# A change to a kernel

A Trainium2 kernel in raw Bass. Each change is traced through the code before it is run; then its result is given, and at the end why.

## The inputs

From the reference program:

~~~python
D_MODEL = 1024
BATCH = 1
SEQ = 1024
DEPTH = 1
DEC_BATCH = 8
DEC_SEQ = 4
PAST_LEN = 1024
PAGE_SIZE = 128
HEAD_DIM = 64
A_HEADS = 8
A_KV_HEADS = 2
A_GROUP = A_HEADS // A_KV_HEADS
IDX_HEADS = 8
IDX_DIM = 64
TOPK_MAX = 256
B_HEADS = 4
N_GROUPS = 3
DILATED_GROUPS = ((128, 1), (512, 4), (2048, 16))
MEM_TOKENS = 256
MEM_HEADS = 4
D_FF = ((8 * D_MODEL // 3 + 255) // 256) * 256
ROPE_THETA = 10000.0
RMS_EPS = 1e-6
BLOCK_Q = 128
A_Q = A_HEADS * HEAD_DIM
A_KV = A_KV_HEADS * HEAD_DIM
IDX_Q = IDX_HEADS * IDX_DIM
B_W = B_HEADS * HEAD_DIM
MEM_W = MEM_HEADS * HEAD_DIM
IN_SPLITS = (A_Q, A_KV, A_KV, IDX_Q, IDX_DIM, IDX_HEADS) + (B_W,) * (3 * N_GROUPS) + (D_MODEL, D_MODEL)
D_IN = sum(IN_SPLITS)
SPLIT_OFFSETS = tuple(int(c) for c in np.cumsum(IN_SPLITS)[:-1])
ATTN_SCALE = HEAD_DIM ** -0.5
IDX_SCALE = (IDX_HEADS * IDX_DIM) ** -0.5
kernel_name = "hybrid_dsa_dilated_gated_decoder_step"
~~~

The reference program's inputs, by name, type and shape:

~~~text
x_prompt: float32 [1, 1024, 1024]
x_sample: float32 [8, 4, 1024]
mem_prompt: float32 [1, 256, 1024]
cache_attn_kv: float32 [1, 80, 128, 2, 2, 64]
cache_idx_k: float32 [1, 80, 128, 64]
cache_win1_kv: float32 [1, 8, 128, 2, 4, 64]
cache_win2_kv: float32 [1, 8, 512, 2, 4, 64]
cache_win3_kv: float32 [1, 8, 1024, 2, 4, 64]
cache_mem_kv: float32 [1, 8, 256, 2, 4, 64]
page_table: int32 [8, 8]
g_mix: float32 [1, 1024]
w_in: float32 [1, 1024, 5704]
w_br_a: float32 [1, 512, 1024]
w_br_b: float32 [1, 256, 1024]
w_out: float32 [1, 1024, 1024]
g_mem: float32 [1, 1024]
w_mem_q: float32 [1, 1024, 256]
w_mem_kv: float32 [1, 1024, 512]
w_mem_o: float32 [1, 256, 1024]
g_ffn: float32 [1, 1024]
w_ffn_in: float32 [1, 1024, 5632]
w_ffn_out: float32 [1, 2816, 1024]
g_final: float32 [1024]
~~~

## The kernel

This version passes the check below. Parts that the changes do not touch are left out, as marked.

~~~python
import numpy as np
import concourse.bass as bass
from concourse import mybir
from contextlib import ExitStack
F32 = mybir.dt.float32
F32R = mybir.dt.float32r
I32 = mybir.dt.int32
ALU = mybir.AluOpType
ACT = mybir.ActivationFunctionType
AX = mybir.AxisListType.X
P = 128
D = 1024
KC = D // P
SEQ = 1024
NT = SEQ // P
DB, DS = 8, 4
NS = DB * DS
T = SEQ + NS
TILES = NT + 1
TP = TILES * P
THIRD = T // 3
PAST, PAGE = 1024, 128
NPG = PAST // PAGE
HD = 64
AH, AKV = 8, 2
IH = 8
BH = 4
# ... lines 28 to 83 left out
def constants():
    c = {}
    c["ident"] = np.eye(P, dtype=np.float32)
    half = HD // 2
# ... lines 88 to 128 left out
def project_and_select(nc, d, sel, spare):
    ctx = ExitStack()
    with ctx:
# ... lines 132 to 140 left out
        ident = sb("ident1", [P, P])
# ... lines 142 to 169 left out
        probs = flat_rope[:, 512:1024]
# ... lines 171 to 173 left out
        logit_t = flat_qi[:, 2048:2048 + 3 * P].rearrange("p (g c) -> p g c", c=P)
# ... lines 175 to 206 left out
        s_row = sem("s_row")
# ... lines 208 to 218 left out
        s_max = sem("s_max")
# ... lines 220 to 311 left out
        with nc.Block() as block:
# ... lines 313 to 413 left out
            def _(act):
                def split_hi(n, j):
                    f = 2 * n + j
                    w = COLS[n][2]
                    act.wait_ge(s_raw[f % RAW], 16 * (f // RAW + 1))
                    if n >= 2:
                        act.wait_ge(s_z, FIRST_STEP[n - 1])
                    act.activation(w_hi[:, n % 2, 4 * j:4 * j + 4, 0:w], w_raw[:, f % RAW, :, 0:w], ACT.Copy).then_inc(s_whi, 1)
# ... lines 422 to 593 left out
            def _(pool):
                def split_lo(n, j):
                    f = 2 * n + j
                    w = COLS[n][2]
                    pool.wait_ge(s_whi, f + 1)
                    pool.tensor_tensor(w_lo[:, n % 2, 4 * j:4 * j + 4, 0:w], w_raw[:, f % RAW, :, 0:w],
                                       w_hi[:, n % 2, 4 * j:4 * j + 4, 0:w].bitcast(F32), ALU.subtract).then_inc(s_wlo, 1)
# ... lines 601 to 792 left out
            def _(pe):
# ... lines 794 to 850 left out
                def dot_pair(p):
# ... lines 852 to 856 left out
                    for c in range(0, n, 512):
                        w = min(512, n - c)
                        for e in range(2):
                            lo = e * HD
# ... lines 861 to 986 left out
def attend_window(nc, d, m_in, w_raw):
    ctx = ExitStack()
    with ctx:
        sb, ps, sem = alloc(nc, ctx)
        ident = sb("ident2", [P, P])
# ... lines 992 to 995 left out
        probs = sb("probs", [P, 3, 1024])
        probs_t = sb("probs_t", [P, 2, 1024])
        p_s = ps("p_s", [P, 2, 1024])
        p_t = ps("p_t", [P, 2, 512])
        p_o = ps("p_o", [P, 512])
        p_x = ps("p_x", [P, 512])
# ... lines 1002 to 1008 left out
        s_exp = sem("w_exp")
# ... lines 1010 to 1025 left out
        with nc.Block() as block:
# ... lines 1027 to 1110 left out
            def _(pe):
# ... lines 1112 to 1118 left out
                def logits(j):
# ... lines 1120 to 1124 left out
                    for h in range(BH):
                        lo = (h % 2) * HD
# ... lines 1127 to 1201 left out
def attend_sparse(nc, d, sel, oa, kv_pages):
    ctx = ExitStack()
    with ctx:
        sb, ps, sem = alloc(nc, ctx)
        ident = sb("ident_a", [P, P])
# ... lines 1207 to 1226 left out
        p_s = ps("pa_s", [P, 2, 512])
        p_o = ps("pa_o", [P, 2, 512])
        p_m = ps("pa_m", [P, 2, 512])
        p_t = ps("pa_t", [P, 2, 512])
# ... lines 1231 to 1237 left out
        s_row = [sem(f"a_row{u}") for u in range(2)]
        s_v = [sem(f"a_v{u}") for u in range(2)]
# ... lines 1240 to 1247 left out
        s_exp = sem("a_exp")
# ... lines 1249 to 1259 left out
        with nc.Block() as block:
            @block.sync
            def _(sp):
                def load_tile(i):
# ... lines 1264 to 1266 left out
                    queries = rows[:, 0:512].rearrange("p (h e) -> p h e", h=AH)
# ... lines 1268 to 1361 left out
            def _(dve):
                done = [0]
                def take(t):
# ... lines 1365 to 1385 left out
                    if kind == "q":
                        lo = q_st[HD:P, i % 3, 4 * c:4 * c + 4, :]
# ... lines 1388 to 1514 left out
def attend_sample_a(nc, d, sel, oa, ob, kv_pages, spare):
    ctx = ExitStack()
    with ctx:
        sb, ps, sem = alloc(nc, ctx)
        ident = sb("ident3", [P, P])
# ... lines 1520 to 1522 left out
        low = sb("low", [P, NT, 2, BH])
# ... lines 1524 to 1530 left out
        k_t = sb("k_t", [P, 2, PAST])
# ... lines 1532 to 1536 left out
        probs = sb("probs3", [P, 9 * P])
# ... lines 1538 to 1541 left out
        p_x = ps("p_x3", [P, 2, 512])
        p_s = ps("p_s3", [P, 2, 512])
        p_n = ps("p_n3", [P, 512])
        p_o = ps("p_o3", [P, 512])
        p_t = ps("p_t3", [P, 2, 512])
# ... lines 1547 to 1550 left out
        s_q = sem("b_q")
# ... lines 1552 to 1562 left out
        s_kt = sem("b_kt")
        s_ktev = sem("b_ktev")
        s_qk = sem("b_qk")
        s_sm = sem("b_sm")
        s_exp = sem("b_exp")
# ... lines 1568 to 1575 left out
        s_olo = sem("b_olo")
        s_obs = sem("b_obs")
        with nc.Block() as block:
# ... lines 1579 to 1603 left out
            def _(act):
# ... lines 1605 to 1610 left out
                for b in range(DB):
# ... lines 1612 to 1615 left out
                    if b % 4 == 3:
                        u = b // 4
                        act.wait_ge(s_sm, u + 1)
                        act.activation(probs[:, 0:NKS], probs[:, 0:NKS], ACT.Exp, scale=-1.0, bias=st[:, u, 0:1],
                                       accum_out=st[:, u, 1:2]).then_inc(s_exp, 1)
# ... lines 1621 to 1625 left out
                for i in range(NT):
                    act.wait_ge(s_ct, i + 1)
                    act.activation(ob[0][:, :, i * P:(i + 1) * P], p_t[:, i % 2, 0:256].rearrange("p (a c) -> p a c", a=2), ACT.Copy).then_inc(s_chi, 1)
                act.wait_ge(s_ot, 1)
                act.activation(oa[0][:, :, SEQ:T], p_n[:, 0:4 * NS].rearrange("p (a c) -> p a c", a=4), ACT.Copy).then_inc(s_ohi, 1)
            @block.gpsimd
            def _(pool):
                pool.memset(v_new[:, :], 0.0).then_inc(s_pad, 1)
                pool.memset(probs[:, NKS:9 * P], 0.0).then_inc(s_pad, 1)
            @block.vector
            def _(dve):
# ... lines 1637 to 1642 left out
                dve.wait_ge(s_q, 48)
# ... lines 1644 to 1664 left out
                def soft(u):
# ... lines 1666 to 1670 left out
                    dve.tensor_reduce(st[:, u, 0:1], probs[:, 0:NKS], AX, ALU.min).then_inc(s_sm, 1)
                def out(u):
                    dve.wait_ge(s_exp, u + 1)
# ... lines 1674 to 1692 left out
                for i in range(NT):
                    dve.wait_ge(s_chi, i + 1)
                    dve.tensor_tensor(ob[1][:, :, i * P:(i + 1) * P], p_t[:, i % 2, 0:256].rearrange("p (a c) -> p a c", a=2),
                                      ob[0][:, :, i * P:(i + 1) * P].bitcast(F32), ALU.subtract).then_inc(s_clo, 1)
# ... lines 1697 to 1702 left out
            def _(pe):
                pe.wait_ge(s_const, 48)
                pe.wait_ge(s_q, 48)
# ... lines 1706 to 1709 left out
                pe.transpose(p_x[:, 1, 0:NS], k_new[:, :], ident[0:NS, 0:NS]).then_inc(s_qt, 1)
                def kv_of(b):
                    return kv_pages[:, b, :, :] if b < PAGED else kv_late[:, b - PAGED, :, :]
                def turn_keys(b):
                    if b >= PAGED:
                        pe.wait_ge(s_kv[b - PAGED], 16 * NPG)
                    if b:
                        pe.wait_ge(s_ktev, b)
# ... lines 1718 to 1721 left out
                    t.then_inc(s_kt, 1)
                def values(u):
                    for c in range(3):
                        pe.wait_ge(s_exp, u + 1)
# ... lines 1726 to 1742 left out
                for b in range(DB):
# ... lines 1744 to 1753 left out
                    pe.wait_ge(s_ktev, b + 1)
# ... lines 1755 to 1778 left out
def mem_project(nc, d, km_t, vm, m_in, w_raw):
    ctx = ExitStack()
    with ctx:
        sb, ps, sem = alloc(nc, ctx)
        ident = sb("ident5", [P, P])
# ... lines 1784 to 1793 left out
        s_hi = sem("m_hi_s")
        s_lo = sem("m_lo_s")
# ... lines 1796 to 1799 left out
        s_kt = sem("m_kt")
        s_ktev = sem("m_ktev")
        s_out = sem("m_out")
        with nc.Block() as block:
# ... lines 1804 to 1812 left out
            def _(act):
# ... lines 1814 to 1818 left out
                a.then_inc(s_hi, 1)
# ... lines 1820 to 1823 left out
                act.wait_ge(s_kt, 1)
                act.activation(km_t[:, :, :].rearrange("p c k -> p (c k)"), p_k[:, :], ACT.Copy).then_inc(s_ktev, 1)
            @block.vector
            def _(dve):
                for u in range(2):
                    dve.wait_ge(s_whi, u + 1)
                    dve.tensor_tensor(w_lo[:, 4 * u:4 * u + 4, :], w_raw[:, 4 * u:4 * u + 4, :], w_hi[:, 4 * u:4 * u + 4, :].bitcast(F32), ALU.subtract).then_inc(s_wlo, 1)
                dve.wait_ge(s_hi, 1)
# ... lines 1832 to 1834 left out
                a.then_inc(s_lo, 1)
            @block.tensor
            def _(pe):
# ... lines 1838 to 1842 left out
                pe.wait_ge(s_lo, 1)
# ... lines 1844 to 1853 left out
                t.then_inc(s_kt, 1)
class InverseRoot:
    def __init__(self, name, sem, inv, p_sum, p_inv, ones, ident, st):
        self.inv, self.p_sum, self.p_inv, self.ones, self.ident, self.st = inv, p_sum, p_inv, ones, ident, st
        self.s_sum, self.s_mean, self.s_root, self.s_col, self.s_wide, self.s_inv = (sem(f"{name}_{x}") for x in ("sum", "mn", "root", "col", "wide", "inv"))
# ... lines 1859 to 1863 left out
    def tensor_wide(self, pe):
        pe.wait_ge(self.s_col, 1)
        for i in range(TILES):
            r = NS if i == NT else P
            if i == NT:
                pe.wait_ge(self.s_inv, 1)
# ... lines 1870 to 1884 left out
    def scalar_wide(self, act):
        for c in range(3):
            w = min(512, T - 512 * c)
            act.wait_ge(self.s_wide, c + 1)
            act.activation(self.inv[:, 512 * c:512 * c + w], self.p_inv[c % 2][:, 0:w], ACT.Copy).then_inc(self.s_inv, 1)
def merge(nc, d, oa, ob, h_t, n, inv, w_first, gains):
    ctx = ExitStack()
    with ctx:
        sb, ps, sem = alloc(nc, ctx)
        ident = sb("ident6", [P, P])
# ... lines 1895 to 1903 left out
        p_x = ps("p_x6", [P, 2, 512])
# ... lines 1905 to 1927 left out
        with nc.Block() as block:
            @block.sync
            def _(sp):
                sp.dma_start(ident[:, :], d["ident"]).then_inc(s_const, 16)
                def load_w(m):
# ... lines 1933 to 1935 left out
                    if m < KC:
                        cols = slice(m * P, (m + 1) * P)
                        sp.dma_start(w_raw[:, m % 2, 0:4, :], d["w_br_a"][0, :, cols].rearrange("(k p) c -> p k c", p=P)).then_inc(s_w[m % 2], 16)
                        sp.dma_start(w_raw[:, m % 2, 4:6, :], d["w_br_b"][0, :, cols].rearrange("(k p) c -> p k c", p=P)).then_inc(s_w[m % 2], 16)
                    else:
                        cols = slice((m - KC) * P, (m - KC + 1) * P)
# ... lines 1942 to 1955 left out
                for s in range(NBR):
# ... lines 1957 to 1959 left out
                    elif s % 2 and 2 <= (s + 1) // 2 < TILES:
# ... lines 1961 to 1973 left out
            def _(act):
                def split_hi(m):
                    act.wait_ge(s_w[m % 2], 32 * (m // 2 + 1))
                    if m >= 2:
                        act.wait_ge(s_y, 3 * (m - 1))
                    k = 6 if m < KC else KC
                    act.activation(w_hi[:, m % 2, 0:k, :], w_raw[:, m % 2, 0:k, :], ACT.Copy).then_inc(s_whi, 1)
                def take_x(i):
                    r = NS if i == NT else P
                    act.wait_ge(s_xt, i + 1)
                    act.activation(h_t[:, 0:4, i * P:i * P + r], p_x[:, 0, :].rearrange("p (k c) -> p k c", c=P)[:, :, 0:r], ACT.Copy).then_inc(s_xa, 1)
                split_hi(0)
                split_hi(1)
                for s, (m, t) in enumerate(steps):
# ... lines 1988 to 2002 left out
                    if t == 2 and m + 2 < 2 * KC:
                        split_hi(m + 2)
# ... lines 2005 to 2014 left out
            def _(dve):
                def split_lo(m):
                    dve.wait_ge(s_whi, m + 1)
                    k = 6 if m < KC else KC
                    dve.tensor_tensor(w_lo[:, m % 2, 0:k, :], w_raw[:, m % 2, 0:k, :], w_hi[:, m % 2, 0:k, :].bitcast(F32), ALU.subtract).then_inc(s_wlo, 1)
                def y_low(s):
                    m, t = steps[s]
                    dve.wait_ge(s_yhi, s + 1)
                    dve.tensor_tensor(n[1][:, m, t * THIRD:(t + 1) * THIRD], prod[:, s % 2, 0, :],
                                      n[0][:, m, t * THIRD:(t + 1) * THIRD].bitcast(F32), ALU.subtract).then_inc(s_ylo, 1)
                def take_x(i):
                    r = NS if i == NT else P
                    dve.wait_ge(s_xt, i + 1)
                    dve.tensor_copy(h_t[:, 4:8, i * P:i * P + r], p_x[:, 1, :].rearrange("p (k c) -> p k c", c=P)[:, :, 0:r]).then_inc(s_xd, 1)
                split_lo(0)
                split_lo(1)
                for s, (m, t) in enumerate(steps):
# ... lines 2032 to 2050 left out
                    if t == 2 and m + 2 < 2 * KC:
                        split_lo(m + 2)
            @block.tensor
            def _(pe):
                pe.wait_ge(s_const, 16)
                def turn_x(i):
# ... lines 2057 to 2061 left out
                    for k in range(KC):
                        x = pe.transpose(p_x[:, k // 4, k % 4 * P:k % 4 * P + r], x_in[i % 2][0:r, k * P:(k + 1) * P], ident[0:r, 0:r])
                    x.then_inc(s_xt, 1)
                for s, (m, t) in enumerate(steps):
# ... lines 2066 to 2075 left out
                    c = slice(t * THIRD, (t + 1) * THIRD)
# ... lines 2077 to 2085 left out
def attend_mem(nc, d, km_t, vm, h_t, n, inv_in, inv_out, w_first, gains):
    ctx = ExitStack()
    with ctx:
        sb, ps, sem = alloc(nc, ctx)
        ident = sb("ident7", [P, P])
# ... lines 2091 to 2094 left out
        qm_t = sb("qm_t", [P, 2, T])
        om = [sb(f"om_{x}", [P, 2, T], F32R) for x in ("hi", "lo")]
        probs = sb("probs7", [P, 2, D])
        probs_t = sb("probs_t7", [P, 2, D])
        om_row = sb("om_row", [P, 2, 256])
        top = sb("top7", [P, 2, BH])
        den = sb("den7", [P, 4, BH])
        rden = sb("rden7", [P, 2, BH])
        k_in = sb("k_in7", [P, 2, 2, 256])
        v_s = sb("v_s7", [P, DB, 2, 256])
        k_t = sb("k_t7", [P, 2, 512])
        q_bd = sb("q_bd7", [P, 2, P])
        logit_t = sb("logit_t7", [P, 2, P])
        probs_s = sb("probs_s7", [P, 256])
        probs_st = sb("probs_st7", [P, 2, P])
        st = sb("st7", [P, 4])
        acc = inv_out
        sq = probs_t[:, :, :].rearrange("p a b -> p (a b)")[:, 0:T].rearrange("p (a c) -> p a c", a=3)
        p_s = ps("p_s7", [P, 4, 512])
        p_t = ps("p_t7", [P, 2, 512])
        p_o = ps("p_o7", [P, 512])
        p_x = ps("p_x7", [P, 512])
# ... lines 2117 to 2120 left out
        s_q = sem("f_q")
        s_qev = sem("f_qev")
        s_pad = sem("f_pad")
        s_bd = sem("f_bd")
        s_k = [sem(f"f_k{u}") for u in range(2)]
        s_v = sem("f_v")
        s_kt = sem("f_kt")
        s_ktev = sem("f_ktev")
        s_g = sem("f_g")
        s_gev = sem("f_gev")
        s_r = sem("f_r")
        s_smax = sem("f_smax")
        s_snm = sem("f_snm")
        s_se = sem("f_se")
        s_srd = sem("f_srd")
        s_spn = sem("f_spn")
        s_spt = sem("f_spt")
        s_sptev = sem("f_sptev")
        s_spv = sem("f_spv")
        s_shi = sem("f_shi")
        s_slo = sem("f_slo")
        s_qk = sem("f_qk")
        s_max = sem("f_max")
        s_nm = sem("f_nm")
        s_exp = sem("f_exp")
# ... lines 2146 to 2150 left out
        s_row = sem("f_row")
        s_ot = sem("f_ot")
        s_ohi = sem("f_ohi")
        s_olo = sem("f_olo")
        s_y = sem("f_y")
        s_h = sem("f_h")
        s_sq = sem("f_sq")
        s_acc = sem("f_acc")
        s_hi = sem("f_hi")
        s_lo = sem("f_lo")
        s_nhi = sem("f_nhi")
        s_nlo = sem("f_nlo")
# ... lines 2163 to 2168 stand in the diff
            @block.sync
            def _(sp):
                sp.dma_start(ident[:, :], d["ident"]).then_inc(s_const, 16)
                sp.dma_start(ones[:, :], d["ones"][:, 0:2]).then_inc(s_const, 16)
                for b in range(DB):
                    if b >= 2:
                        sp.wait_ge(s_kt, b - 1)
                    src = d["cache_mem_kv"][b].rearrange("(a p) c -> p a c", p=P)
                    sp.dma_start(k_in[:, b % 2, :, :], src[:, :, 0:256]).then_inc(s_k[b % 2], 16)
                    sp.dma_start(v_s[:, b, :, :], src[:, :, 256:512]).then_inc(s_v, 16)
# ... lines 2179 to 2184 left out
                    sp.dma_start(w_first[:, D * e:D * e + D].rearrange("p (k c) -> p k c", k=KC), win[:, :, DFF * e:DFF * e + P]).then_inc(s_first, 16)
                sp.wait_ge(s_first, 32)
            @block.scalar
            def _(act):
                def split_hi(f):
                    u = f % 2
                    if f >= 2:
# ... lines 2192 to 2207 stand in the diff
                    act.wait_ge(s_kt, b + 1)
                    if b >= 2:
                        act.wait_ge(s_g, b - 1)
                    act.activation(k_t[:, b % 2, :], p_t[:, b % 2, :], ACT.Copy).then_inc(s_ktev, 1)
                act.wait_ge(s_g, DB)
# ... lines 2213 to 2218 stand in the diff
                        act.wait_ge(s_pt, i + 1)
                        if i >= 2:
                            act.wait_ge(s_pv, i - 1)
                        act.activation(probs_t[:, i % 2, 0:512], p_t[:, 0, :], ACT.Copy).then_inc(s_ptA, 1)
                    i = it - 1
                    if 0 <= i < NT:
                        act.wait_ge(s_nm, i + 1)
                        if i >= 2:
                            act.wait_ge(s_pt, i - 1)
                        for h in range(BH):
# ... lines 2229 to 2248 stand in the diff
                    h = h_t[:, m, x]
                    act.activation(n[0][:, m, x], h, ACT.Copy, scale=gains[:, 1, m:m + 1]).then_inc(s_nhi, 1)
                    if m == 0:
                        act.activation(acc[:, x], h, ACT.Square).then_inc(s_sq, 1)
                    else:
                        c = s - t - 1
                        if c >= 3:
# ... lines 2256 to 2258 left out
            def _(pool):
                pool.memset(q_bd[:, :, :], 0.0).then_inc(s_pad, 1)
# ... lines 2261 to 2266 left out
                        pool.wait_ge(s_acc, done)
                    a = acc[:, t * THIRD:(t + 1) * THIRD]
                    pool.tensor_tensor(a, a, sq[:, done % 3, :], ALU.add).then_inc(s_acc, 1)
                    done += 1
            @block.vector
            def _(dve):
                def split_lo(f):
# ... lines 2274 to 2315 stand in the diff
                        dve.wait_ge(s_pv, i + 1)
                        dve.reciprocal(den[:, i % 4, :], den[:, i % 4, :]).then_inc(s_rd, 1)
                        dve.wait_ge(s_rd, i + 1)
                        if i >= 2:
                            dve.wait_ge(s_ot, i - 1)
                        dve.tensor_tensor(om_row[:, i % 2, :].rearrange("p (h e) -> p h e", h=BH), p_o[:, 0:256].rearrange("p (h e) -> p h e", h=BH),
                                          den[:, i % 4, :].unsqueeze(2).broadcast_to([P, BH, HD]), ALU.mult).then_inc(s_row, 1)
                    i = it - 2
                    if 0 <= i < NT:
                        dve.wait_ge(s_pt, i + 1)
                        if i >= 2:
                            dve.wait_ge(s_pv, i - 1)
                        dve.tensor_copy(probs_t[:, i % 2, 512:1024], p_t[:, 1, :]).then_inc(s_ptD, 1)
                    i = it
                    if i < NT:
                        dve.wait_ge(s_qk, i + 1)
                        if i >= 2:
                            dve.wait_ge(s_exp, i - 1)
                        dve.tensor_reduce(rden[:, i % 2, :].rearrange("p (a c) -> p c a", a=2),
# ... lines 2335 to 2340 stand in the diff
                        dve.tensor_tensor(om[1][:, :, i * P:(i + 1) * P], p_x[:, 0:256].rearrange("p (a c) -> p a c", a=2),
                                          om[0][:, :, i * P:(i + 1) * P].bitcast(F32), ALU.subtract).then_inc(s_olo, 1)
                def next_low(s):
                    m, t = outs[s]
                    x = slice(t * THIRD, (t + 1) * THIRD)
# ... lines 2346 to 2360 stand in the diff
                    dve.tensor_tensor(h, h, p_s[:, s % 4, 0:THIRD], ALU.add).then_inc(s_h, 1)
                    if 0 < s <= KC:
# ... lines 2363 to 2415 stand in the diff
                            lo = h % 2 * HD
                            m = pe.matmul(p_s[:, i % 2 * 2 + h % 2, h // 2 * 256:h // 2 * 256 + 256], qm_t[lo:lo + HD, h // 2, i * P:(i + 1) * P],
                                          km_t[lo:lo + HD, h // 2, :], start=True, stop=True)
                        m.then_inc(s_qk, 1)
                    i = it - 3
                    if 0 <= i < NT:
                        pe.wait_ge(s_row, i + 1)
# ... lines 2423 to 2429 stand in the diff
                    i = it - 1
                    if 0 <= i < NT:
                        pe.wait_ge(s_exp, i + 1)
                        if i:
                            pe.wait_ge(s_ptA, i)
                            pe.wait_ge(s_ptD, i)
                        for c in range(8):
                            m = pe.transpose(p_t[:, c // 4, c % 4 * P:(c % 4 + 1) * P], probs[:, i % 2, c * P:(c + 1) * P], ident[:, :])
                        m.then_inc(s_pt, 1)
                    i = it - 2
                    if 0 <= i < NT:
                        pe.wait_ge(s_ptA, i + 1)
# ... lines 2442 to 2472 stand in the diff
                        for p, (a, b) in enumerate(((w_hi, om[0]), (w_hi, om[1]), (w_lo, om[0]))):
                            y = pe.matmul(p_s[:, s % 4, 0:THIRD], a[:, w], b[:, k, x], start=(k == 0 and p == 0), stop=(k == 1 and p == 2))
                    y.then_inc(s_y, 1)
def feed_forward(nc, d, h_t, n, inv, w_first, gains):
    ctx = ExitStack()
    with ctx:
        sb, ps, sem = alloc(nc, ctx)
        ident = sb("ident8", [P, P])
# ... lines 2481 to 2496 left out
        root = InverseRoot("g_r", sem, inv, p_y[:, 0, :], [p_y[:, 1, :], p_y[:, 0, :]], ones, ident, sb("root8", [P, 3, TILES]))
# ... lines 2498 to 2500 left out
        s_half = [sem(f"g_half{x}") for x in ("hi", "lo")]
# ... lines 2502 to 2505 left out
        s_ghi, s_glo, s_ohi, s_olo = sem("g_ghi"), sem("g_glo"), sem("g_ohi"), sem("g_olo")
# ... lines 2507 to 2513 left out
        s_t, s_sq, s_mean, s_root, s_inv, s_n = sem("g_t"), sem("g_sq"), sem("g_mean"), sem("g_root"), sem("g_inv"), sem("g_n")
# ... lines 2515 to 2537 left out
        with nc.Block() as block:
            @block.sync
            def _(sp):
                win = d["w_ffn_in"][0].rearrange("(k p) c -> p k c", p=P)
                def load(j, u, slot):
# ... lines 2543 to 2548 left out
                    if u:
                        for v in range(2):
                            if not pair_is(j, 0):
                                sp.wait_ge(s_ohi, 2 * j - 1 + v)
                                sp.wait_ge(s_olo, 2 * j - 1 + v)
# ... lines 2554 to 2557 left out
                sp.wait_ge(s_olo, 2 * PAIRS)
# ... lines 2559 to 2566 left out
            def _(act):
# ... lines 2568 to 2584 left out
                def step(j, u, slot):
# ... lines 2586 to 2590 left out
                    for t in range(3):
# ... lines 2592 to 2594 left out
                        act.activation(a_hi[:, slot, t, :], prod[:, (u + t) % 2, :], ACT.Copy).then_inc(s_ahi, 1)
                split_gate(0, 0)
                root.scalar_root(act)
                root.scalar_wide(act)
# ... lines 2599 to 2608 left out
            def _(dve):
                def split_first():
                    dve.wait_ge(s_half[0], 1)
                    dve.tensor_tensor(g_lo[:, 0, 0, :], g_raw[0][:, 0, :], g_hi[:, 0, 0, :].bitcast(F32), ALU.subtract).then_inc(s_half[1], 1)
                    dve.wait_ge(s_ghi, 1)
                    dve.tensor_tensor(g_lo[:, 0, 1, :], g_raw[0][:, 1, :], g_hi[:, 0, 1, :].bitcast(F32), ALU.subtract).then_inc(s_glo, 1)
                def late_low(m, t):
                    x = slice(t * THIRD, (t + 1) * THIRD)
                    dve.scalar_tensor_tensor(out=n[1][:, m, x], in0=h_t[:, m, x], scalar=gains[:, 1, m:m + 1], in1=n[0][:, m, x].bitcast(F32),
                                             op0=ALU.mult, op1=ALU.subtract).then_inc(s_low, 1)
                def split_gate(f, u):
                    dve.wait_ge(s_ghi, f + 1)
                    dve.tensor_tensor(g_lo[:, u, :, :], g_raw[u][:, :, :], g_hi[:, u, :, :].bitcast(F32), ALU.subtract).then_inc(s_glo, 1)
                def split_out(j):
                    for u in range(2):
                        dve.wait_ge(s_ohi, 2 * j + u + 1)
                        dve.tensor_tensor(o_lo[:, u, :], o_raw[:, u, :], o_hi[:, u, :].bitcast(F32), ALU.subtract).then_inc(s_olo, 1)
# ... lines 2626 to 2632 left out
                def step(j, u, slot):
# ... lines 2634 to 2638 left out
                    for t in range(3):
                        x = slice(t * THIRD, (t + 1) * THIRD)
# ... lines 2641 to 2654 left out
                        dve.tensor_tensor(a_lo[:, slot, t, :], prod[:, (u + t) % 2, :], a_hi[:, slot, t, :].bitcast(F32), ALU.subtract).then_inc(s_alo, 1)
# ... lines 2656 to 2661 left out
                root.vector(dve)
                dve.wait_ge(root.s_inv, 3)
# ... lines 2664 to 2668 left out
                def out_row(i):
                    r = NS if i == NT else P
                    dve.wait_ge(s_root, i + 1)
                    dve.reciprocal(stat[0:r, i, 3:4], stat[0:r, i, 2:3]).then_inc(s_inv, 1)
                    dve.wait_ge(s_inv, i + 1)
# ... lines 2674 to 2687 left out
            def _(pe):
                def gate_up(j, u):
                    f = 2 * j + u
                    if first(j, u):
                        for half in s_half:
                            pe.wait_ge(half, 1)
# ... lines 2694 to 2696 left out
                    for t in range(3):
                        if not first(j, u):
                            pe.wait_ge(s_up, 3 * f + t - 2)
                        elif t:
                            pe.wait_ge(s_low, KC * t)
                        for e in range(2):
# ... lines 2703 to 2705 left out
                            for k in range(KC):
                                w = slice(k * P, (k + 1) * P)
# ... lines 2708 to 2711 left out
                        if first(j, u) and t == 0:
                            pe.wait_ge(s_id, 32)
                            root.tensor_sum(pe)
                        if first(j, u) and t == 1:
                            root.tensor_wide(pe)
                def out(j, parity, order):
                    pe.wait_ge(s_ohi, 2 * j + 2)
                    pe.wait_ge(s_olo, 2 * j + 2)
                    pe.wait_ge(s_alo, 6 * j + 6)
                    for q, (m, t) in enumerate(order):
                        if not (pair_is(j, 0) and q < 2):
                            pe.wait_ge(s_h, OUTS * j + q - 1)
                        w = slice(m * P, (m + 1) * P)
# ... lines 2725 to 2740 left out
                def step(j, u, slot):
                    gate_up(j, u)
                    if u == 0 and not pair_is(j, 0):
                        out(j - 1, 1 - slot, each)
                steps(pe, step)
                out(PAIRS - 1, (PAIRS - 1) % 2, last)
def run_phases(nc, d):
    with ExitStack() as outer:
        def on(stack, name, shape, dt=F32, side="left"):
            return stack.enter_context(nc.sbuf_tensor(name, shape, dt, side=side))
        with ExitStack() as mixers:
            with ExitStack() as choice:
# ... lines 2753 to 2755 left out
                inv_ffn = on(outer, "inv_ffn", [P, T])
# ... lines 2757 to 2763 left out
                oa = [on(mixers, f"oa_{x}", [P, 4, T], F32R) for x in ("hi", "lo")]
                kv_pages = on(choice, "kv_pages", [P, PAGED, NPG, 2 * P], side="right")
                attend_sparse(nc, d, sel, oa, kv_pages)
                ob = [on(mixers, f"ob_{x}", [P, 2, T], F32R) for x in ("hi", "lo")]
# ... lines 2768 to 2835 left out
~~~

## The check

Each version is built for the chip and then run in the instruction-level simulator with its race detector on. The run must end, and the outputs must be finite and agree with the reference within bounds. A version can fail by a data race, a semaphore race, a deadlock, NaN or inf, wrong values, a read of memory that it has not written, or a refusal by the build. The simulator fills memory that was never written with NaN and refuses most reads of bytes that still belong to an earlier tile.

## Change 1, to the kernel above

~~~diff
--- before.py
+++ after.py
@@ -2163,6 +2163,9 @@
         s_first = sem("f_first")
         root = InverseRoot("f_n", sem, inv_in, p_x, [p_t[:, 0, :], p_t[:, 1, :]], ones, ident, sb("root7", [P, 3, TILES]))
         NQ = 6
+        THIRDS = (2, 0, 1)
+        MEM_FROM = 3
+        ready = [-(-(t + 1) * THIRD // P) for t in range(2)] + [NT]
         outs = [(m, t) for t in range(3) for m in range(KC)]
         LAST = NT + 4
         with nc.Block() as block:
@@ -2192,16 +2195,16 @@
                         act.wait_ge(s_w[u], 16)
                         act.wait_ge(s_q, NQ)
                     act.activation(w_hi[:, D * u:D * u + D], w_raw[:, D * u:D * u + D], ACT.Copy).then_inc(s_whi, 1)
-                def high(t):
-                    x = slice(t * THIRD, (t + 1) * THIRD)
+                def high(j):
+                    x = slice(THIRDS[j] * THIRD, (THIRDS[j] + 1) * THIRD)
                     for k in range(KC):
-                        if t == 0 and k == 4:
+                        if j == 0 and k == 4:
                             split_hi(1)
                         act.activation(n[0][:, k, x], h_t[:, k, x], ACT.Copy, scale=gains[:, 0, k:k + 1]).then_inc(s_hi, 1)
                 split_hi(0)
                 high(0)
+                high(1)
                 root.scalar_root(act)
-                high(1)
                 root.scalar_wide(act)
                 high(2)
                 for b in range(DB):
@@ -2213,6 +2216,16 @@
                 act.activation(logit_t[:, :, :], p_x[:, 0:256].rearrange("p (a c) -> p a c", a=2), ACT.Copy).then_inc(s_gev, 1)
                 act.wait_ge(s_snm, 1)
                 act.activation(probs_s[:, :], p_x[:, 256:512], ACT.Exp, scale=ATT_SCALE, bias=st[:, 1:2], accum_out=st[:, 2:3]).then_inc(s_se, 1)
+                def sample_weights():
+                    act.wait_ge(s_spt, 1)
+                    act.activation(probs_st[:, :, :], p_x[:, 0:256].rearrange("p (a c) -> p a c", a=2), ACT.Copy).then_inc(s_sptev, 1)
+                def sample_rows():
+                    act.wait_ge(s_spv, 1)
+                    for c in range(2):
+                        for half in range(2):
+                            r = HD * half
+                            e = act.activation(om[0][r:r + HD, c, SEQ:T], p_o[r:r + HD, c * P + 2 * c + half:(c + 1) * P:BH], ACT.Copy)
+                    e.then_inc(s_shi, 1)
                 for it in range(LAST):
                     i = it - 2
                     if 0 <= i < NT:
@@ -2229,20 +2242,16 @@
                             e = act.activation(probs[:, i % 2, h * 256:(h + 1) * 256], p_s[:, i % 2 * 2 + h % 2, h // 2 * 256:h // 2 * 256 + 256], ACT.Exp,
                                                scale=ATT_SCALE, bias=top[:, i % 2, h:h + 1], accum_out=den[:, i % 4, h:h + 1])
                         e.then_inc(s_exp, 1)
+                    if it == 1:
+                        sample_weights()
+                    if it == 2:
+                        sample_rows()
+                    if it in (4, 6):
+                        split_hi(it // 2)
                     i = it - 3
                     if 0 <= i < NT:
                         act.wait_ge(s_ot, i + 1)
                         act.activation(om[0][:, :, i * P:(i + 1) * P], p_x[:, 0:256].rearrange("p (a c) -> p a c", a=2), ACT.Copy).then_inc(s_ohi, 1)
-                split_hi(2)
-                split_hi(3)
-                act.wait_ge(s_spt, 1)
-                act.activation(probs_st[:, :, :], p_x[:, 0:256].rearrange("p (a c) -> p a c", a=2), ACT.Copy).then_inc(s_sptev, 1)
-                act.wait_ge(s_spv, 1)
-                for c in range(2):
-                    for half in range(2):
-                        r = HD * half
-                        e = act.activation(om[0][r:r + HD, c, SEQ:T], p_o[r:r + HD, c * P + 2 * c + half:(c + 1) * P:BH], ACT.Copy)
-                e.then_inc(s_shi, 1)
                 for s, (m, t) in enumerate(outs):
                     act.wait_ge(s_h, s + 1)
                     x = slice(t * THIRD, (t + 1) * THIRD)
@@ -2274,42 +2283,53 @@
                     u = f % 2
                     dve.wait_ge(s_whi, f + 1)
                     dve.tensor_tensor(w_lo[:, D * u:D * u + D], w_raw[:, D * u:D * u + D], w_hi[:, D * u:D * u + D].bitcast(F32), ALU.subtract).then_inc(s_wlo, 1)
-                def low(t):
-                    x = slice(t * THIRD, (t + 1) * THIRD)
+                def low(j):
+                    x = slice(THIRDS[j] * THIRD, (THIRDS[j] + 1) * THIRD)
                     for k in range(KC):
-                        if t == 0 and k == 4:
+                        if j == 0 and k == 4:
                             split_lo(1)
-                        dve.wait_ge(s_hi, t * KC + k + 1)
+                        dve.wait_ge(s_hi, j * KC + k + 1)
                         dve.scalar_tensor_tensor(out=n[1][:, k, x], in0=h_t[:, k, x], scalar=gains[:, 0, k:k + 1], in1=n[0][:, k, x].bitcast(F32),
                                                  op0=ALU.mult, op1=ALU.subtract).then_inc(s_lo, 1)
                 def queries(s):
-                    t, c = s // 2, s % 2
+                    t, c = THIRDS[s // 2], s % 2
                     x = slice(t * THIRD, (t + 1) * THIRD)
                     dve.wait_ge(s_q, s + 1)
                     dve.wait_ge(root.s_inv, 3)
                     dve.tensor_tensor(qm_t[:, c, x], p_s[:, s % 4, 0:THIRD], inv_in[:, x], ALU.mult).then_inc(s_qev, 1)
                 split_lo(0)
                 low(0)
+                low(1)
                 root.vector(dve)
-                low(1)
-                low(2)
-                for s in range(NQ):
-                    queries(s)
+                queries(0)
+                queries(1)
                 dve.wait_ge(s_pad, 1)
-                dve.wait_ge(s_qev, NQ)
+                dve.wait_ge(s_qev, 2)
                 for c in range(2):
                     for half in range(2):
                         r = HD * half
                         e = dve.tensor_copy(q_bd[r:r + HD, c, 2 * c + half:P:BH], qm_t[r:r + HD, c, SEQ:T])
                 e.then_inc(s_bd, 1)
+                low(2)
+                for s in range(2, NQ - 1):
+                    queries(s)
                 dve.wait_ge(s_r, 1)
                 dve.tensor_reduce(st[:, 0:1], p_x[:, 256:512], AX, ALU.max).then_inc(s_smax, 1)
                 dve.wait_ge(s_smax, 1)
                 dve.tensor_scalar(st[:, 1:2], st[:, 0:1], -ATT_SCALE, None, ALU.mult).then_inc(s_snm, 1)
+                queries(NQ - 1)
                 dve.wait_ge(s_se, 1)
                 dve.reciprocal(st[:, 3:4], st[:, 2:3]).then_inc(s_srd, 1)
                 dve.wait_ge(s_srd, 1)
                 dve.tensor_scalar(probs_s[:, :], probs_s[:, :], st[:, 3:4], None, ALU.mult).then_inc(s_spn, 1)
+                def sample_low():
+                    dve.wait_ge(s_shi, 1)
+                    for c in range(2):
+                        for half in range(2):
+                            r = HD * half
+                            e = dve.tensor_tensor(om[1][r:r + HD, c, SEQ:T], p_o[r:r + HD, c * P + 2 * c + half:(c + 1) * P:BH],
+                                                  om[0][r:r + HD, c, SEQ:T].bitcast(F32), ALU.subtract)
+                    e.then_inc(s_slo, 1)
                 for it in range(LAST):
                     i = it - 3
                     if 0 <= i < NT:
@@ -2335,6 +2355,10 @@
                                           p_s[:, i % 2 * 2:i % 2 * 2 + 2, :].rearrange("p a (c k) -> p a c k", c=2), AX, ALU.max).then_inc(s_max, 1)
                         dve.wait_ge(s_max, i + 1)
                         dve.tensor_scalar(top[:, i % 2, :], rden[:, i % 2, :], -ATT_SCALE, None, ALU.mult).then_inc(s_nm, 1)
+                    if it == 2:
+                        sample_low()
+                    if it in (4, 6):
+                        split_lo(it // 2)
                     i = it - 3
                     if 0 <= i < NT:
                         dve.wait_ge(s_ohi, i + 1)
@@ -2346,15 +2370,6 @@
                     dve.wait_ge(s_nhi, s + 1)
                     dve.scalar_tensor_tensor(out=n[1][:, m, x], in0=h_t[:, m, x], scalar=gains[:, 1, m:m + 1], in1=n[0][:, m, x].bitcast(F32),
                                              op0=ALU.mult, op1=ALU.subtract).then_inc(s_nlo, 1)
-                split_lo(2)
-                split_lo(3)
-                dve.wait_ge(s_shi, 1)
-                for c in range(2):
-                    for half in range(2):
-                        r = HD * half
-                        e = dve.tensor_tensor(om[1][r:r + HD, c, SEQ:T], p_o[r:r + HD, c * P + 2 * c + half:(c + 1) * P:BH],
-                                              om[0][r:r + HD, c, SEQ:T].bitcast(F32), ALU.subtract)
-                e.then_inc(s_slo, 1)
                 for s, (m, t) in enumerate(outs):
                     h = h_t[:, m, t * THIRD:(t + 1) * THIRD]
                     dve.wait_ge(s_y, s + 1)
@@ -2363,53 +2378,78 @@
                         next_low(s - 1)
             @block.tensor
             def _(pe):
+                def turn_mem(b):
+                    pe.wait_ge(s_k[b % 2], 16 * (b // 2 + 1))
+                    if b >= 2:
+                        pe.wait_ge(s_ktev, b - 1)
+                    else:
+                        pe.wait_ge(root.s_inv, 3)
+                    for a in range(2):
+                        for c in range(2):
+                            x = pe.transpose(p_t[:, b % 2, (2 * a + c) * P:(2 * a + c + 1) * P], k_in[:, b % 2, a, c * P:(c + 1) * P], ident[:, :])
+                    x.then_inc(s_kt, 1)
+                def dot_mem(b):
+                    if b == 0:
+                        pe.wait_ge(s_bd, 1)
+                    pe.wait_ge(s_ktev, b + 1)
+                    for a in range(2):
+                        for c in range(2):
+                            x = pe.matmul(p_x[:, a * P + 16 * b:a * P + 16 * b + 16], k_t[:, b % 2, (2 * a + c) * P:(2 * a + c + 1) * P],
+                                          q_bd[:, c, 16 * b:16 * b + 16], start=(c == 0), stop=(c == 1))
+                    x.then_inc(s_g, 1)
+                def turn_mem_logits():
+                    pe.wait_ge(s_gev, 1)
+                    for a in range(2):
+                        x = pe.transpose(p_x[:, 256 + a * P:256 + (a + 1) * P], logit_t[:, a, :], ident[:, :])
+                    x.then_inc(s_r, 1)
+                def turn_mem_weights():
+                    pe.wait_ge(s_spn, 1)
+                    for a in range(2):
+                        x = pe.transpose(p_x[:, a * P:(a + 1) * P], probs_s[:, a * P:(a + 1) * P], ident[:, :])
+                    x.then_inc(s_spt, 1)
+                def mem_values():
+                    pe.wait_ge(s_sptev, 1)
+                    pe.wait_ge(s_v, 16 * DB)
+                    for b in range(DB):
+                        for c in range(2):
+                            for a in range(2):
+                                x = pe.matmul(p_o[:, c * P + 16 * b:c * P + 16 * b + 16], v_s[:, b, a, c * P:(c + 1) * P],
+                                              probs_st[:, a, 16 * b:16 * b + 16], start=(a == 0), stop=(a == 1))
+                    x.then_inc(s_spv, 1)
                 for s in range(NQ):
-                    t, c = s // 2, s % 2
+                    t, c = THIRDS[s // 2], s % 2
                     if s >= 4:
                         pe.wait_ge(s_qev, s - 3)
                     for k in range(KC):
                         if c == 0:
-                            if t == 0 and k % 4 == 0:
+                            if s == 0 and k % 4 == 0:
                                 pe.wait_ge(s_wlo, k // 4 + 1)
-                            pe.wait_ge(s_lo, KC * t + k + 1)
+                            pe.wait_ge(s_lo, KC * (s // 2) + k + 1)
                         w = slice(k * 256 + c * P, k * 256 + (c + 1) * P)
                         x = slice(t * THIRD, (t + 1) * THIRD)
                         for p, (a, b) in enumerate(((w_hi, n[0]), (w_hi, n[1]), (w_lo, n[0]))):
                             m = pe.matmul(p_s[:, s % 4, 0:THIRD], a[:, w], b[:, k, x], start=(k == 0 and p == 0), stop=(k == KC - 1 and p == 2))
-                    m.then_inc(s_q, 1)
-                    if s == 1:
+                        if k == KC - 1:
+                            m.then_inc(s_q, 1)
+                        slot = KC * (s - MEM_FROM) + k
+                        if 0 <= slot < 2 * DB:
+                            if slot % 2 == 0:
+                                turn_mem(slot // 2)
+                            elif slot >= 3:
+                                dot_mem((slot - 3) // 2)
+                        elif slot == 2 * DB:
+                            dot_mem(DB - 1)
+                        elif slot == 2 * DB + 4:
+                            turn_mem_logits()
+                    if s == 0:
                         pe.wait_ge(s_const, 32)
                         root.tensor_sum(pe)
-                    if s == 2:
+                    if s == 1:
                         root.tensor_wide(pe)
-                pe.wait_ge(root.s_inv, 3)
-                for b in range(DB + 1):
-                    if b < DB:
-                        pe.wait_ge(s_k[b % 2], 16 * (b // 2 + 1))
-                        if b >= 2:
-                            pe.wait_ge(s_ktev, b - 1)
-                        for a in range(2):
-                            for c in range(2):
-                                x = pe.transpose(p_t[:, b % 2, (2 * a + c) * P:(2 * a + c + 1) * P], k_in[:, b % 2, a, c * P:(c + 1) * P], ident[:, :])
-                        x.then_inc(s_kt, 1)
-                    if b:
-                        if b == 1:
-                            pe.wait_ge(s_bd, 1)
-                        pe.wait_ge(s_ktev, b)
-                        q = slice(16 * (b - 1), 16 * b)
-                        for a in range(2):
-                            for c in range(2):
-                                x = pe.matmul(p_x[:, a * P + 16 * (b - 1):a * P + 16 * b], k_t[:, (b - 1) % 2, (2 * a + c) * P:(2 * a + c + 1) * P],
-                                              q_bd[:, c, q], start=(c == 0), stop=(c == 1))
-                        x.then_inc(s_g, 1)
-                pe.wait_ge(s_gev, 1)
-                for a in range(2):
-                    x = pe.transpose(p_x[:, 256 + a * P:256 + (a + 1) * P], logit_t[:, a, :], ident[:, :])
-                x.then_inc(s_r, 1)
-                pe.wait_ge(s_qev, NQ)
                 for it in range(LAST):
                     i = it
                     if i < NT:
+                        pe.wait_ge(s_qev, 4 if i < 2 else NQ)
                         if i >= 2:
                             pe.wait_ge(s_exp, i - 1)
                         for h in range(BH):
@@ -2423,7 +2463,7 @@
                         if i:
                             pe.wait_ge(s_olo, i)
                         else:
-                            pe.wait_ge(s_se, 1)
+                            pe.wait_ge(s_sptev, 1)
                         for c in range(2):
                             m = pe.transpose(p_x[:, c * P:(c + 1) * P], om_row[:, i % 2, c * P:(c + 1) * P], ident[:, :])
                         m.then_inc(s_ot, 1)
@@ -2442,31 +2482,25 @@
                         pe.wait_ge(s_ptD, i + 1)
                         if i:
                             pe.wait_ge(s_row, i)
+                        else:
+                            pe.wait_ge(s_slo, 1)
                         for h in range(BH):
                             for a in range(2):
                                 m = pe.matmul(p_o[:, h * HD:(h + 1) * HD], probs_t[:, i % 2, h * 256 + a * P:h * 256 + (a + 1) * P],
                                               vm[:, a, h * HD:(h + 1) * HD], start=(a == 0), stop=(a == 1))
                         m.then_inc(s_pv, 1)
-                pe.wait_ge(s_spn, 1)
-                pe.wait_ge(s_olo, NT)
-                for a in range(2):
-                    x = pe.transpose(p_x[:, a * P:(a + 1) * P], probs_s[:, a * P:(a + 1) * P], ident[:, :])
-                x.then_inc(s_spt, 1)
-                pe.wait_ge(s_sptev, 1)
-                pe.wait_ge(s_v, 16 * DB)
-                pe.wait_ge(s_row, NT)
-                for b in range(DB):
-                    for c in range(2):
-                        for a in range(2):
-                            x = pe.matmul(p_o[:, c * P + 16 * b:c * P + 16 * b + 16], v_s[:, b, a, c * P:(c + 1) * P],
-                                          probs_st[:, a, 16 * b:16 * b + 16], start=(a == 0), stop=(a == 1))
-                x.then_inc(s_spv, 1)
+                    if it == 0:
+                        turn_mem_weights()
+                    if it == 1:
+                        mem_values()
                 pe.wait_ge(s_whi, 4)
                 pe.wait_ge(s_wlo, 4)
-                pe.wait_ge(s_slo, 1)
+                pe.wait_ge(s_exp, NT)
                 for s, (m, t) in enumerate(outs):
                     if s >= 4:
                         pe.wait_ge(s_h, s - 3)
+                    if m == 0:
+                        pe.wait_ge(s_olo, ready[t])
                     x = slice(t * THIRD, (t + 1) * THIRD)
                     for k in range(2):
                         w = slice(k * D + m * P, k * D + (m + 1) * P)
~~~

### Trace

1. Hunks in order.
- Constants: `THIRDS = (2, 0, 1)`, `MEM_FROM = 3`, `ready`.
- Scalar: `high(j)` indexes thirds through THIRDS, and `high(1)` moves before `scalar_root`. `sample_weights`, `sample_rows` and `split_hi(2)`/`(3)` move into the loop at it=1, 2, 4, 6 (probs_st, om[0], w_hi).
- Vector: `low`/`queries` are permuted. The q_bd copy waits `s_qev` 2, and `queries(5)` sits after the `s_snm` increment. `sample_low` and `split_lo(2)`/`(3)` move into the loop.
- Tensor: the cache work becomes helpers inside the projection loop (p_t, p_x). The wait `s_qev, NQ` before the loop becomes `pe.wait_ge(s_qev, 4 if i < 2 else NQ)`. `turn_mem_weights` and `mem_values` go to it=0 and 1 (p_x, p_o).
- Tensor gates: the first `s_ot` transposes wait `s_sptev`, the first `s_pv` matmuls wait `s_slo`, and the output matmuls wait `s_exp, NT` and `s_olo, ready[t]`.

2. Constants. THIRD = 1056 // 3 = 352. `-(-(t + 1) * THIRD // P)` gives -(-352 // 128) = 3 and -(-704 // 128) = 6, so ready = [3, 6, 8]. Third 0 ends at column 352, inside tile 2, and third 1 ends at 704, inside tile 5. Third 2 also needs columns 1024:1056 of om. These come from `s_shi` and `s_slo`, and PE waits `s_slo` 1 before `s_pv` 1. The counts match the columns.

3. Could the normalisation root deadlock? Scalar runs high(0), high(1), scalar_root, scalar_wide, high(2). Vector runs low(0), low(1), root.vector, queries(0). PE at s=0 needs `s_lo` up to 8, then issues tensor_sum. At s=1 c is 1, so there are no `s_lo` waits, and then it issues tensor_wide. PE asks for `s_lo` 9 only at s=2, and low(1) supplies it without PE. tensor_wide waits `s_col` and `s_inv` 1. The unseen parts of root lie outside the diff, and the printed order has no cycle.

4. The interleaved cache work. slot = 8*(s-3)+k. At s=3, k=0 is turn_mem(0), k=2 is turn_mem(1), k=3 is dot_mem(0), k=4 is turn_mem(2), and k=7 is dot_mem(2). At s=4, slot 14 is turn_mem(7) and slot 15 is dot_mem(6). At s=5, slot 16 is dot_mem(7) and slot 20 is turn_mem_logits. turn_mem(2) waits `s_ktev` 1. Scalar's b=0 copy needs only `s_kt` 1, and its b=2 copy needs `s_g` 1, from slot 3. dot_mem(0) waits `s_bd`, which Vector raises after queries(0) and queries(1), before low(2). PE has issued both of those projections by then. p_t 0 and 1 served as p_inv, and turn_mem(0) and (1) wait `root.s_inv` 3, which closes that reuse. The open projection group is in p_s, a different tensor from p_x and p_t, so the `start=True` matmuls of the cache work do not clear its written bits.

5. Vector's middle part. low(2) needs `s_hi` 24, from high(2) after scalar_wide. queries(2), (3), (4) need `s_q` 3 to 5. PE at s=4 waits `s_qev` 1 and at s=5 waits `s_qev` 2, both met earlier. `s_r` comes at slot 20 after `s_gev`, which needs only `s_g` 8. Then `s_snm`, and queries(5) with `s_q` 6. No cycle appears here.

6. Which p_s banks are live when the attention loop starts? Projections write `p_s[:, s % 4, 0:THIRD]`: s=0..3 use banks 0..3, s=4 bank 0, s=5 bank 1. Each [512] fp32 slice is 2 KiB, one bank. Vector's evacuation reads `p_s[:, s % 4, 0:THIRD]` in queries(s) and increments `s_qev`. The attention matmuls write `p_s[:, i % 2 * 2 + h % 2, ...]`, so i=0 writes banks 0 and 1, and i=1 banks 2 and 3.

7. Is i=0 held until queries(4) and queries(5) have read banks 0 and 1? The old code waited `s_qev` NQ = 6 before the loop. The new gate for i=0 is `s_qev` 4, which shows that queries(0) to (3) are done. In data terms that is enough for qm_t: tiles 0 and 1 are columns 0..255, in third 0, projected at s=2, 3. For PSUM reuse it is not: `s_qev` 5 marks bank 0 read and 6 marks bank 1 read.

8. Can another chain close it? Before it=0 PE last waited `s_gev` (slot 20), then issued s=5, k=5..7 and `m.then_inc(s_q, 1)`. `s_gev` comes from Scalar after `s_g` 8, with no link to queries(4) or (5). Vector's queries(5) begins with `dve.wait_ge(s_q, s + 1)`, that is 6, met only when that last matmul completes. The root calls after the k loop belong to s=0 and s=1. At it=0 the only other printed condition, `s_exp`, needs i >= 2. Thus PE goes straight from the last projection matmul to `p_s` bank 0 and bank 1 with `start=True`. `turn_mem_weights`, whose `s_spn` wait would imply queries(5), comes after these matmuls in the same trip.

9. The consequence: `queries(5)` reads p_s bank 1, columns 0:352, on Vector while PE writes bank 1, columns 0:256 and 256:512, for h=1 and h=3, unordered. queries(4) against bank 0 has the same lack of an edge, though timing may let it finish. The Trainium skill's PSUM page says that a TensorE write and a VectorE access in one bank and quadrant at once raise a collision error and that the hardware does not stall; here the bytes overlap too. The i=1 writes to banks 2 and 3 are covered by `s_qev` 4.

10. Remaining moves. Sample weights: PE writes p_x 0:256 after `s_spn`, which follows `s_se`, so Scalar's read of p_x 256:512 is over. `s_spt` goes to Scalar at it=1, after exp(0), whose `s_nm` 1 comes from Vector at it=0. PE's mem_values at it=1 waits `s_sptev` and needs nothing later. At it=2 PE issues transposes(1) after `s_exp` 2, then waits `s_slo`. Scalar runs sample_rows after exp(1), and Vector runs sample_low after `s_qk` 3, which PE issued at the top of it=2. No deadlock. p_o is written for `s_pv` 1 only after `s_slo` 1, which closes Vector's read, and `s_shi` precedes it.

11. Splits: split_hi(2) at it=4 waits `s_q` 6, so w_hi has no reader left. split_lo(2) waits `s_whi` 3, raised in the same trip before Scalar's wait on `s_ot` 2. The output matmuls into p_s wait `s_exp` 8, hence `s_nm` 8, which follows the last reduction. That reuse is ordered.

12. Weighing: every printed chain makes progress, and the new operands keep forms that were legal before. The fault is the weakened gate `s_qev` 4 at i=0, which leaves the reads of p_s banks 0 and 1 by queries(4) and (5) unordered with PE's overwrite. It needs no rare schedule, because queries(5) cannot begin before PE is already free to write. The forecast is a data race on p_s, ahead of any wrong logits it would cause.

Verdict before the run: it fails with a data race (chance of passing: 4 in 100).

### Result

The version failed with a data race.

~~~text
PsumBankConflict: PSUM bank conflict (core 0): PE WRITE(p_s7) and the earlier DVE READ(p_s7) both use PSUM bank 0, partitions 0-31, and nothing orders them: the earlier instruction is DVE instruction #1352 and engine PE is only synchronized with DVE instructions through #1351.
Prior Instruction I-16019 : DVE TensorTensor wait:S[f_n_inv]>=3 out=[dt.float32@qm_t_set+352:[[2112, 128], [1, 352]]] in=[dt.float32@p_s7_set:[[2048, 128], [1, 352]], dt.float32@inv_mem_set+352:[[1056, 128], [1, 352]]] op=AluOpType.mult  update:S[f_qev]++1
Current Instruction I-16506 :  PE Matmult wait:S[f_qev]>=4 out=[dt.float32@p_s7_set:[[2048, 128], [1, 256]]] in=[dt.float32@inv_ffn_set:[[1056, 64], [1, 256]], dt.float32@qm_t_set:[[2112, 64], [1, 128]]] start_tensor_calc=True stop_tensor_calc=True tile_size=(64, 128) tile_position=(0, 0) 
~~~

## Trying a fix

Steps 7 to 9 found this fault. PE's Matmult behind `S[f_qev]>=4` overwrites bank 0 of p_s7, which DVE's #1352, `queries(4)`, reads; PE is synchronized through #1351 only. Bank 1 needs count 6, so the gate must supply NQ from i=0.

~~~diff
--- before.py
+++ after.py
@@ -2450,5 +2450,5 @@
                     i = it
                     if i < NT:
-                        pe.wait_ge(s_qev, 4 if i < 2 else NQ)
+                        pe.wait_ge(s_qev, NQ)
                         if i >= 2:
                             pe.wait_ge(s_exp, i - 1)
~~~

Count 6 of `s_qev` follows the reads of `queries(4)` and `queries(5)`, so PE writes banks 0 and 1 only afterwards. The new risk is a cycle: `queries(5)` needs `s_q` 6 and the earlier `s_r`, both issued by PE before this wait, and nothing from the loop. The moved sample work seems ordered by `s_spn`, `s_sptev` and `s_slo`. What remains is a hidden fault in left-out lines, such as the weight loads; a pass is likely. Chance of passing: 90 in 100.

The patched version passed the check.

The pass confirms that `pe.wait_ge(s_qev, NQ)` orders the first trip behind `queries(4)` and `queries(5)` and closes no cycle; the patched version was not run on a chip. It cures the fault. It gives up one overlap, the first trip's logits beside those evacuations; the second trip's logits already came after them, because `turn_mem_weights` waits for `s_spn`, which Vector raises after `queries(5)`. The rest of the change stays. The bank choice `i % 2 * 2 + h % 2` and its readers are another place to mend. No hunk was tested alone.

## Why change 1 failed

PE may rewrite a PSUM bank only when the last read of it in the same quadrants is ordered before the write, by the count of the wait or through another chain. The rule rests on the PSUM page of the Trainium skill: a TensorE write and a VectorE read in one bank and quadrant at once raise an error and spoil the read. The wait for `NQ` before the loop protected these lines. A chip would likely be harmed, above all at bank 1, where `queries(5)` becomes ready only when PE does.

The trace in hindsight. Steps 7 and 8 decided it and hold: the first compared the gate's count with those that mark banks 0 and 1 read, the second found no other chain. Step 9 put bank 1 first; the message names the bank 0 pair, the first write in PE's order, and the same gate leaves bank 1 open. The pass of the patched version, which keeps the moved cache work, the splits and the `ready` gates, agrees with steps 3, 4, 5, 10 and 11 for the simulator. Step 3 leaned on left-out parts of `InverseRoot`.

To carry over. When a full wait before a loop is cut to a smaller count so that its first trip can start early, check the count against the last reader of each PSUM bank that trip overwrites, and not only against the operands it needs. Where the count falls short, look for another chain that orders that read before the write.
